# A change to a kernel

A Trainium2 kernel in Tile. Each change is traced through the code before it is run; then its result is given, and at the end why.

## The inputs

From the reference program:

~~~python
D_MODEL = 1024
BATCH = 1
SEQ = 256
DEPTH = 1
MEM_LEN = 256
HEAD_DIM = 128
ATTN_HEADS = 6
ATTN_KV_HEADS = 2
ATTN_GROUP = ATTN_HEADS // ATTN_KV_HEADS
WINDOW = 128
BLOCK = 128
ROPE_DIM = HEAD_DIM // 4
ROPE_THETA = 500000.0
LRU_WIDTH = 768
LRU_BLOCKS = 6
LRU_BLOCK_W = LRU_WIDTH // LRU_BLOCKS
CONV_WIDTH = 4
CONV_LEFT = CONV_WIDTH // 2
LRU_C = 8.0
MEM_HEADS = 4
N_BRANCH = 3
PEER_HEADS = 8
PEER_KEYS = 128
PEER_EXPERTS = PEER_KEYS * PEER_KEYS
PEER_QDIM = 256
PEER_HALF = PEER_QDIM // 2
PEER_TOPK = 16
PEER_CHUNK = 128
EPS = 1e-6
NEG_INF = -1e30
ATTN_Q_W = ATTN_HEADS * HEAD_DIM
ATTN_KV_W = ATTN_KV_HEADS * HEAD_DIM
MEM_Q_W = MEM_HEADS * HEAD_DIM
GATE_W = N_BRANCH * D_MODEL
IN_W = ATTN_Q_W + 2 * ATTN_KV_W + 2 * LRU_WIDTH + MEM_Q_W + GATE_W
DEPTH_2 = 2
CHUNK = 64
HEAD_DIM_2 = 64
N_MIX_HEADS = D_MODEL // HEAD_DIM_2
SELF_HEADS = N_MIX_HEADS - MEM_HEADS
SWA_KV_HEADS = 3
SWA_GROUP = SELF_HEADS // SWA_KV_HEADS
WINDOW_CHUNKS = WINDOW // CHUNK
def setup_inputs(seed=0):
    out = dict(first_inputs(seed))
    for name, value in second_inputs(seed + 1).items():
        if name != "x":
            out[name + "_2"] = value
    return out
def setup_inputs(seed=0):
    import zlib
    import numpy as np
    out = dict(_drawn_inputs(seed))
    spreads = {}
    factors = {'g_mix': 2.704,
     'g_mem': 7.698,
     'gate_b': 7.988,
     'attn_sink': 64.0,
     'lru_br': 22.965,
     'lru_bi': 16.587,
     'attn_sinks_2': 8.0,
     'b_router_2': 6.066,
     'g_ffn': 8.0}
    for name, (base, spread) in spreads.items():
        noise = np.random.default_rng([zlib.crc32(name.encode()), seed]).standard_normal(out[name].shape)
        drawn = base * np.exp(spread * noise) if base else spread * noise
        out[name] = __import__('jax').numpy.asarray(drawn.astype(out[name].dtype))
    for name, factor in factors.items():
        out[name] = (out[name] * factor).astype(out[name].dtype)
    return out
~~~

## The kernel

This version passes the check below. Parts that the changes do not touch are left out, as marked.

~~~python
from contextlib import ExitStack
import numpy as np
import concourse.bass as bass
import concourse.tile as tile
from concourse import mybir
F32 = mybir.dt.float32
FR = mybir.dt.float32r
BF = mybir.dt.bfloat16
HF = mybir.dt.float16
I32 = mybir.dt.int32
U32 = mybir.dt.uint32
AF = mybir.ActivationFunctionType
# ... lines 13 to 16 left out
D = 1024
# ... lines 18 to 21 left out
NE = 8
# ... lines 23 to 36 left out
def constants():
# ... lines 38 to 64 left out
    return {k: np.ascontiguousarray(v, dtype=np.float32) for k, v in parts.items()}
def layout(a):
    c = np.ascontiguousarray
    d = {}
    d["x"] = a["x"][0].reshape(2, 128, D).transpose(1, 0, 2)
    d["mem"] = a["mem"][0].reshape(2, 128, D).transpose(1, 0, 2)
# ... lines 71 to 85 left out
    d["w_o"] = a["w_out"][0].reshape(8, 128, D)
# ... lines 87 to 90 left out
    d["w_vt"] = a["peer_v"][0].reshape(128, 128, D)
    for l in range(2):
# ... lines 93 to 95 left out
        d[f"w_o2{l}"] = a["w_out_2"][l].reshape(8, 128, D)
# ... lines 97 to 105 left out
    wo = a["w_ffn_out_2"][0].reshape(NF, 1, 128, D)
# ... lines 107 to 109 left out
    d["w_e"] = np.concatenate([wi, wo], 2).reshape(NE * 66, 128, 1024)
# ... lines 111 to 119 left out
    d.update({"c_" + k: v for k, v in constants().items()})
    return {k: c(v) for k, v in d.items()}
class Stream:
    def __init__(self, nc, pool, nraw, nhl):
        self.nc = nc
        self.items, self.pos, self.nl, self.ns = [], 0, 0, 0
        self.raws, self.split, self.held = {}, {}, None
        self.clock = 0
        self.still, self.lag, self.late = False, False, []
        self.free = {"raw": [], "hl": []}
        self.extend(pool, nraw, nhl, None, "b")
    def extend(self, pool, nraw, nhl, limit, tag):
        for i in range(nraw):
            self.free["raw"].append((-1, limit, pool, f"raw{tag}{i}"))
        for i in range(nhl):
            self.free["hl"].append((-1, limit, pool, f"w{tag}{i}"))
    def add(self, key, ap, lo=0, hi=None):
        for i in range(lo, ap.shape[0] if hi is None else hi):
            self.items.append((key, ap[i], ap.shape[2]))
    def end(self, key):
        return max(i for i, t in enumerate(self.items) if t[0] == key) + 1
# ... lines 141 to 147 left out
    def _give(self, kind, f):
        self.clock += 1
        if f[1] is None or self.pos < f[1]:
            self.free[kind].append((self.clock,) + f[1:])
    def _load(self):
        f = self._slot("raw", self.nl)
        if f is None:
            return False
        key, ap, n = self.items[self.nl]
# ... lines 157 to 161 left out
    def split_(self):
# ... lines 163 to 166 left out
        key, ap, n = self.items[j]
# ... lines 168 to 170 left out
        self.nc.scalar.activation(h[:, :n], r[:, :n], AF.Copy)
        self.late.append((h, l, r, n, rf))
# ... lines 173 to 177 left out
    def lows(self, most=99):
        for h, l, r, n, rf in self.late[:most]:
            self.nc.vector.tensor_sub(l[:, :n], r[:, :n], h[:, :n].bitcast(F32))
            self._give("raw", rf)
        self.late = self.late[most:]
    def load(self):
        did = False
        while self.nl < len(self.items) and self._load():
            did = True
        return did
    def ahead(self):
        if not self.still:
            self.lows()
        while True:
            did = self.load()
# ... lines 193 to 196 left out
    def spare(self):
        assert self.nl == len(self.items)
        f = self._slot("raw", self.nl - 1)
# ... lines 200 to 204 left out
    def keep(self, key):
        assert self.items[self.pos][0] == key, (self.items[self.pos][0], key)
# ... lines 207 to 216 left out
        h, l, self.held = self.keep(key)
# ... lines 218 to 251 left out
class Pools(ExitStack):
    def __exit__(self, *e):
        super().__exit__(None, None, None)
        return False
def program(ctx, tc, A, out, dbg=None, stop=None, force=False):
    nc = tc.nc
    V, T, G, E = nc.vector, nc.scalar, nc.gpsimd, nc.tensor
    def dump(name, ap):
        if dbg is not None and name in dbg:
# ... lines 261 to 264 left out
    def pool(stack, name, bufs=1, side=None):
        kw = {} if side is None else {"side": side}
        return stack.enter_context(tc.tile_pool(name=name, bufs=bufs, reuse_waits="tile", **kw))
    const = pool(ctx, "const")
    strm = pool(ctx, "strm")
    psum = ctx.enter_context(tc.tile_pool(name="psum", bufs=4, space=PSUM))
    resid = pool(ctx, "resid")
    small = pool(ctx, "small", 3)
    x1d = ctx.enter_context(tc.tile_pool(name="dram", bufs=1, space=bass.MemoryType.DRAM)).tile([128, 2, D], F32, name="x1d")
    ctx.enter_context(tc.manual_schedule())
    st = Stream(nc, strm, 5, 3)
# ... lines 276 to 285 left out
    def mm(p, a, b, s, e):
        E.matmul(p, a, b, start=s, stop=e)
    def mm_fm(p, h, l, xh, xl, s, e):
        mm(p, h, xh, s, False)
        mm(p, h, xl, False, False)
        mm(p, l, xh, False, e)
    def mm_tm(p, h, l, xh, xl, s, e):
        mm(p, xh, h, s, False)
        mm(p, xh, l, False, False)
        mm(p, xl, h, False, e)
    def warm(n, src=None):
        if n:
            p = pa()
            b = (ident if src is None else src).bitcast(BF)
            for _ in range(n):
                mm(p[:, :256], b[:, :128], b[:, :256], True, True)
    def split_to(h, l, src):
        T.activation(h, src, AF.Copy)
        V.tensor_sub(l, src, h.bitcast(F32))
# ... lines 305 to 316 left out
    def fm_tile(p, blk, nk, xh, xl, first=False):
        if first:
            b = [blk() for _ in range(nk)]
            for i, (w, x) in enumerate(((0, xh), (0, xl), (1, xh))):
                for k in range(nk):
                    mm(p, b[k][w], x[:, k], i + k == 0, i == 2 and k == nk - 1)
# ... lines 323 to 332 left out
                if i == 0:
                    yield
            evac(m, p)
            yield
    def lin_tm(key, nk, kk, n, xh, xl, accs, evac=None):
        accs = accs()
        for k in range(nk):
            if k % kk == 0:
                h, l = st.take(key)
            for tt in range(2):
                for p, c0, cn in accs[tt]:
                    s = slice((k % kk) * n + c0, (k % kk) * n + c0 + cn)
                    t = slice(tt * 128, tt * 128 + 128)
                    mm_tm(p, h[:, s], l[:, s], xh[:, k, t], xl[:, k, t], k == 0, k == nk - 1)
            if k == nk - 1 and evac is not None:
                evac(accs)
            if k % kk == kk - 1:
                yield
    def tail_tm(key, nk, R, xh, xl, acc, after, first=True, need=None):
        def one(t, k, h, l, ns=(0, 1)):
            ts = slice(t * 128, t * 128 + 128)
            for n in ns:
                mm_tm(acc[t][n], h[:, HS[n]], l[:, HS[n]], xh(k)[:, ts], xl(k)[:, ts], first and k == 0, k == nk - 1)
        if not acc:
            acc.extend([pb(), pb()] for _ in range(2))
        for k in range(nk - R):
            if need is not None:
                need(k)
            h, l = st.take(key)
            for t in range(2):
                one(t, k, h, l)
            yield
        held = [st.keep(key) for _ in range(R)]
        yield from halves(held, lambda t, n, i, h, l: one(t, nk - R + i, h, l, (n,)), after)
    def halves(held, one, after):
        for t in range(2):
            for n in range(2):
                for i, (h, l, f) in enumerate(held):
                    one(t, n, i, h, l)
                    if t and n:
                        st.free_hl(f)
                    if i == 1:
                        yield
                after(t, n)
                yield
# ... lines 378 to 384 stand in the diff
        for half in range(2):
            p = pa()
            for i in range(4):
                k = half * 4 + i
                E.transpose(p[:, i * 128:i * 128 + 128], src[:, k * 128:k * 128 + 128], ident)
            pv = p.rearrange("p (k t) -> p k t", k=4)
            h, l = xh[:, half * 4:half * 4 + 4, s], xl[:, half * 4:half * 4 + 4, s]
            T.activation(h, pv, AF.Copy)
            low = lambda l=l, pv=pv, h=h: V.tensor_sub(l, pv, h.bitcast(F32))
            if later is None:
                low()
            else:
                later.append(low)
    def call(fs):
        for f in fs:
            f()
    def rsqrt_ops(v, n, s=1.0):
        ymt = small.tile([128, 4, 2], F32, name="rs")
        yi = ymt[:, 3].bitcast(I32)
        y, m, t = (ymt[:, i, :n] for i in range(3))
        y0 = yi[:, :n].bitcast(F32)
        def square(c):
            if n == 1:
                return [lambda: V.scalar_tensor_tensor(m, c, v, c, op0=OP.mult, op1=OP.mult)]
            return [lambda: V.tensor_mul(m, c, c), lambda: V.tensor_mul(m, m, v)]
        ops = [lambda: V.tensor_scalar(yi[:, :n], v.bitcast(I32), -0.5, 1597463007.0, op0=OP.mult, op1=OP.add)]
        ops += square(y0)
        ops += [lambda: V.scalar_tensor_tensor(y, m, -3.0, y0, op0=OP.add, op1=OP.mult)]
        ops += square(y)
        ops += [lambda: V.tensor_scalar(t, m, -0.1875 / 16 * s, 0.625 / 4 * s, op0=OP.mult, op1=OP.add),
                lambda: V.tensor_mul(t, t, m),
                lambda: V.scalar_tensor_tensor(y, t, -0.9375 * s, y, op0=OP.add, op1=OP.mult)]
        return y, ops
    def rsqrt(v, n, s=1.0):
        y, ops = rsqrt_ops(v, n, s)
        call(ops)
        return y
    def spread(ops, others):
        others = list(others)
        for f in ops:
            f()
            if others:
                others.pop(0)()
        call(others)
    def rms_a(src, junk, n, ss, acc=None):
# ... lines 430 to 432 left out
        T.activation(junk[:, s], src[:, s], AF.Square, accum_out=ss[:, n:n + 1])
    def rms_b(src, ss, g, dst):
        v = small.tile([128, 1], F32, name="rv")
        V.tensor_scalar(v, ss[:, 0:1], ss[:, 1:2], D * 1e-6, op0=OP.add, op1=OP.add)
        r = rsqrt(v, 1, D ** 0.5)
        for s in HS:
            V.scalar_tensor_tensor(dst[:, s], src[:, s], r[:, :1], g[:, s], op0=OP.mult, op1=OP.mult)
# ... lines 440 to 482 left out
    def rms_acc(x, junk, acc):
        def a(t, n, hold):
            if n == 0:
                hold[t] = small.tile([128, 2], F32, name="ss")
            rms_a(x[:, t], junk[t], n, hold[t], acc[t])
# ... lines 488 to 495 left out
        V.tensor_scalar(q, e, 2.0, None, op0=OP.add)
# ... lines 497 to 502 left out
        V.scalar_tensor_tensor(p, p, 1.0, s, op0=OP.add, op1=OP.mult)
        V.tensor_scalar(p, p, 2.0, None, op0=OP.mult)
# ... lines 505 to 532 left out
    def rope(qt, m0, n, perm, C, Sn, tmp):
        p = pa()
        mm(p[:, :n * 256], perm, flat(qt[:, m0:m0 + n]), True, True)
# ... lines 536 to 540 left out
    def attention(tp, heads, lag=2):
        ps, P, PT, po = {}, {}, {}, {}
        def segs(hd):
            return [(0, 128), (128, 256)] if hd.get("tri") else [(0, 256), (256, 256)]
        def s1(h):
# ... lines 546 to 548 left out
            for qt in range(2):
                o, w = segs(hd)[qt]
                mm(p[:, o:o + w], q[:, qt * 128:qt * 128 + 128], k[:, :w], True, hd["mode"] != "fox")
                if hd["mode"] == "fox":
                    sel, nc_ = hd["ncum"]
                    mm(p[:, o:o + w], sel[:, hd["i"]:hd["i"] + 1].to_broadcast([128, 128]), nc_[:, :w], False, True)
# ... lines 555 to 604 left out
        def s4(h):
# ... lines 606 to 610 left out
            for n_, (qt, kt) in enumerate(blocks):
                E.transpose(p[:, n_ * 128:n_ * 128 + 128], es[qt][:, kt * 128:kt * 128 + 128], ident)
            t = tp.tile([128, 512], F32, name="pt", bufs=2)
            if h % 2:
                T.activation(t[:, :W], p[:, :W], AF.Copy)
# ... lines 616 to 618 left out
        def s5(h):
            t = PT.pop(h)
            hd = heads[h]
            if hd["first"]:
                po[0] = pa()
            p = po[0][hd["base"]:hd["base"] + hd["d"], :256]
            mm(p, hd["v"](0), t[:, :256], True, False)
            if hd.get("tri"):
                mm(p[:, 128:], hd["v"](1), t[:, 256:384], False, True)
            else:
                mm(p, hd["v"](1), t[:, 256:], False, True)
            if hd["last"]:
                hd["finish"](hd["i"], po[0][:, :256])
        at, i, n = [], 0, 0
        while n < len(heads) or (at and i <= at[-1] + lag + 1):
            if n < len(heads) and heads[n].get("ready", lambda: True)():
                s1(n)
                s2(n)
                at.append(i)
# ... lines 638 to 642 left out
            yield
    ORDER = (6, 7, 0, 1, 2, 3, 4, 5)
    st.add("xl", A["w_xl"])
    st.add("kvk", A["w_kvk"])
    st.add("kvv", A["w_kvv"])
    st.add("qk", A["w_qk"], 6, 8)
    st.add("v", A["w_v"])
    st.add("qk", A["w_qk"], 0, 6)
    st.add("qm", A["w_qm"])
    st.add("gl", A["w_gl"])
    for t, m in (("g", 0), ("g", 1), ("p", 0), ("g", 2), ("p", 1), ("g", 3), ("p", 2), ("p", 3)):
        st.add("mrg", A["w_mrg"], m * 10 + (0 if t == "g" else 6), m * 10 + (6 if t == "g" else 10))
    st.add("wo", A["w_o"])
    st.add("pq", A["w_pq"])
    st.add("u", A["w_u"])
    st.add("vt", A["w_vt"])
    st.add("kv0k", A["w_kv2k0"])
    st.add("kv0v", A["w_kv2v0"])
    st.add("s", A["w_s"], 8, 10)
    st.add("s", A["w_s"], 6, 8)
    st.add("s", A["w_s"], 0, 2)
    st.add("sv", A["w_sv"])
    st.add("s", A["w_s"], 2, 6)
    for k in ORDER:
        st.add("wo20", A["w_o20"], k, k + 1)
    st.add("kv1k", A["w_kv2k1"])
    LAG = 4
    for m in range(NF):
        st.add("ffn", A["w_ffn"], 3 * m, 3 * m + 2)
        if m >= LAG:
            q = m - LAG
            st.add("ffn", A["w_ffn"], 3 * q + 2, 3 * q + 3)
    for q in range(NF - LAG, NF):
        st.add("ffn", A["w_ffn"], 3 * q + 2, 3 * q + 3)
    st.add("kv1v", A["w_kv2v1"])
    st.add("f", A["w_f"], 12, 14)
    st.add("f", A["w_f"], 6, 8)
    st.add("fv", A["w_fv"])
    for m in (0, 8, 2, 10, 4):
        st.add("f", A["w_f"], m, m + 2)
    for k in ORDER:
        st.add("wo21", A["w_o21"], k, k + 1)
    for n in range(NE * 11 + 1):
        if n < NE * 11:
            st.add("e", A["w_e"], n * 6, n * 6 + 4)
# ... lines 688 to 702 stand in the diff
        qk = pA.tile([128, 8, 256], F32, name="qk")
        va = pA.tile([128, 2, 256], F32, name="va")
        qm = pA.tile([128, 4, 256], F32, name="qm")
        km = misc[:, 0:1024].rearrange("p (m t) -> p m t", m=4)
        vm = misc[:, 1024:2048].rearrange("p (a b) -> p a b", a=2)
        mt = misc.rearrange("p (a b) -> p a b", a=2)
        catH = pA.tile([128, 16, 256], FR, name="catH")
        catL = pA.tile([128, 16, 256], FR, name="catL")
        mh, ml = catH[:, 8:16], catL[:, 8:16]
        vec = pA.tile([128, 24 + 24 + 6 + 36], F32, name="vec")
        lw = pA.tile([128, 24, 128], F32, name="lw")
        lwf = flat(lw)
        gts = [lwf[:, i * 1536:i * 1536 + 1536].rearrange("p (b m t) -> p b m t", b=3, m=2) for i in range(2)]
        phl = Pools()
        pha.push(lambda *e: phl.close())
        pl = pool(phl, "pl")
        xpad = pl.tile([128, 6, 260], F32, name="xpad")
        xc = pl.tile([128, 6, 256], F32, name="xc")
        rg = pl.tile([128, 2, 6, 256], F32, name="rg")
        ig = pl.tile([128, 2, 6, 256], F32, name="ig")
        gl = pl.tile([128, 6, 256], F32, name="gl")
        tz = [flat(xpad)[:, :1536].rearrange("p (a b) -> p a b", a=6), pl.tile([128, 6, 256], F32, name="tz")]
        rgf = rg.rearrange("p a b c -> p (a b c)")
        igf = ig.rearrange("p a b c -> p (a b c)")
        gB = [rgf[:, 0:1024], rgf[:, 1024:2048]]
        hn = [igf[:, 0:1024], igf[:, 1024:2048], igf[:, 2048:3072], rgf[:, 2048:3072]]
        nc.sync.dma_start(xt[:, 0], A["x"][:, 0])
        nc.scalar.dma_start(gB[0], rows(A["gmix"], D))
        nc.sync.dma_start(xt[:, 1], A["x"][:, 1])
        ident = load_const(const, "ident", nc.scalar)
        V.memset(qk[:, 0], 0.0)
        warm(40, qk[:, 0])
        st.load()
        nc.gpsimd.dma_start(vec, A["vec"])
        sinkb = pA.tile([128, 6], F32, name="sinkb")
        nc.gpsimd.dma_start(sinkb, rows(A["sink"], 6))
        C, Sn, rope_work = rope_tables(pA, A["pos"], 0, flat(gl), "ra")
        perm = load_const(pA, "perma")
        iota = load_const(const, "iota")
        G.memset(xpad[:, :, 0:2], 0.0)
        G.memset(xpad[:, :, 258:260], 0.0)
        ss = small.tile([128, 2, 2], F32, name="ss2")
        for t in range(2):
            for n, s in enumerate(HS):
                T.activation(hn[2][:, s], xt[:, t, s], AF.Square, accum_out=ss[:, t, n:n + 1])
        for i in range(2):
            nc.scalar.dma_start(mt[:, i], A["mem"][:, i])
        nc.scalar.dma_start(gB[1], rows(A["gmem"], D))
        for t in range(2):
            rms_b(xt[:, t], ss[:, t], gB[0], hn[t])
        st.still = True
# ... lines 754 to 758 left out
        st.still = False
# ... lines 760 to 765 left out
        def ev_xl(m, p):
            T.activation(xpad[:, m:m + 2, 2:258], p.rearrange("p (m t) -> p m t", m=2), AF.Copy)
# ... lines 768 to 787 left out
        def lru():
# ... lines 789 to 798 left out
            for d in range(2):
                for kind, dst, b in ((0, rg, br), (1, ig, bi)):
                    for h in range(0, 6, 2):
                        p = pa()
                        for i in range(2):
                            mm(p[:, i * 256:i * 256 + 256], lw[:, (d * 2 + kind) * 6 + h + i], xc[:, h + i], True, True)
                        for i in range(2):
                            c = d * 6 + h + i
                            T.activation(dst[:, d, h + i], p[:, i * 256:i * 256 + 256], AF.Sigmoid, bias=b[:, c:c + 1])
# ... lines 808 to 845 left out
            for q in (slice(0, 3), slice(3, 6)):
# ... lines 847 to 850 left out
                split_to(catH[:, 6:12][:, q], catL[:, 6:12][:, q], ig[:, 0, q])
                yield
        def copy_to(dst):
            return lambda m, p: T.activation(flat(dst[:, m:m + 2]), p, AF.Copy)
        later, gl_in = [], []
        def ev_gl(m, p):
            T.activation(flat(gl[:, m:m + 2]), p, AF.Copy)
            gl_in.append(m)
        def ev_qk(m, p):
            T.activation(flat(qk[:, m:m + 2]), p, AF.Copy)
            later.append(lambda: rope(qk, m, 2, perm, C, Sn, tmpA))
        def ev_kvv(accs):
            for t in range(2):
                T.activation(vm[:, t], accs[t][0][0], AF.Copy)
        def ev_v(accs):
            for t in range(2):
                T.activation(va[:, t], accs[t][0][0], AF.Copy)
# ... lines 868 to 882 left out
        def fin(o):
            return lambda h, p: split_to(catH[:, o + h], catL[:, o + h], p)
        heads = []
        for h in range(6):
            heads.append(dict(q=qk[:, h], k=qk[:, 6 + h // 3], v=(lambda kt, h=h: va[:, kt, (h // 3) * 128:(h // 3) * 128 + 128]),
                              base=0, d=128, first=True, last=True, i=h, finish=fin(0), mode="win",
                              scale=128.0 ** -0.5, mask=wmask, sinkb=sinkb))
        for h in range(4):
            heads.append(dict(q=qm[:, h], k=km[:, h], v=(lambda kt, h=h: vm[:, kt, h * 128:h * 128 + 128]),
                              base=0, d=128, first=True, last=True, i=h, finish=fin(12), mode="mem", scale=128.0 ** -0.5))
# ... lines 893 to 906 left out
        phl.close()
# ... lines 908 to 912 left out
        st.extend(p1, 1, 2, st.end("wo"), "m")
        def proj(mp):
# ... lines 915 to 926 left out
            split_to(flat(mgH[:, mp * 2:mp * 2 + 2]), flat(mgL[:, mp * 2:mp * 2 + 2]), gf[:, 0])
# ... lines 928 to 934 left out
        nc.gpsimd.dma_start(gB, rows(A["gffn"], D))
# ... lines 936 to 941 left out
    ph1, ph0 = Pools(), Pools()
    ctx.push(lambda *e: ph1.close())
    ctx.push(lambda *e: ph0.close())
    act = [None, pool(ph1, "pR", side="right").tile([128, 64, 256], F32, name="act1")]
    act[0] = pool(ph0, "pL").tile([128, 64, 256], F32, name="act0")
    idT = misc[:, 0:768].rearrange("p (a b) -> p a b", a=3)
# ... lines 948 to 984 left out
    def routing():
        V.tensor_copy(io16, iota[:, :16, None].to_broadcast([128, 16, 16]))
        for tt in range(2):
# ... lines 988 to 991 left out
            for c in range(4):
                p = pa()
                for i in range(4):
                    hp = c * 4 + i
                    mm(p[:, i * 128:i * 128 + 128], qf[:, hp, t], keys[:, hp], True, True)
                for i in (0, 2):
                    hs = [c * 4 + i, c * 4 + i + 1]
                    yield from top16([p[:, (i + q) * 128:(i + q) * 128 + 128] for q in range(2)],
                                     [tv[:, h] for h in hs], [tu[:, h] for h in hs])
# ... lines 1001 to 1044 left out
            T.activation(idT[:, :, t], p[:, :384].rearrange("p (a b) -> p a b", a=3), AF.Copy)
            yield
    st.lag = True
    rt = routing()
    weave(lin_fm("pq", range(0, 16, 2), XH, XL, lambda m, p: T.activation(flat(qf[:, m:m + 2]), p, AF.Copy)),
# ... lines 1050 to 1063 left out
    io8 = misc[:, 768:1280].bitcast(HF).rearrange("p (a b) -> p a b", b=8)
    ib = misc[:, 1280:1536].bitcast(HF).rearrange("p (a b) -> p a b", a=2)
    gp = misc[:, 1536:1792].bitcast(HF).rearrange("p (a b) -> p a b", a=2)
# ... lines 1067 to 1072 left out
    ohc = [ap.bitcast(HF).rearrange("p (q k t) -> p q k t", q=2, t=8) for ap in (xt[:, 1, 0:512], misc[:, 0:512])]
    ohb = [xt[:, 1, i:i + 256].bitcast(HF).rearrange("p (k t) -> p k t", t=8) for i in (512, 768)]
    def g_phase(half):
# ... lines 1076 to 1085 left out
        for n in range(32):
# ... lines 1087 to 1091 left out
            for i in range(8):
                for q in range(2):
                    mm(p[:, i * 64:i * 64 + 64], a[:, :, i], c[:, q, :, i], q == 0, q == 1)
# ... lines 1095 to 1098 left out
    def v_parts(half):
        done = set()
        def need(k):
            for q in (k, k + 1):
                if q < 32 and q not in done:
                    done.add(q)
                    s = (q % 4) * 2
                    split_to(XH[:, s:s + 2], XL[:, s:s + 2], act[half][:, q * 2:q * 2 + 2])
        return need
    def v_phase(half, R, after):
        need = v_parts(half)
        def part(X):
            def f(k):
                need(k // 2)
                return X[:, k % 8]
            return f
        if half == 0:
            vacc.extend([[pb(), pb()] for _ in range(2)])
        for k in range(64 - R):
            need(k // 2)
            h, l = st.take("vt")
            for t in range(2):
                v_mm(half, k, t, h, l)
            yield
        if R:
            held = [st.keep("vt") for _ in range(R)]
            for k in range(64 - R, 64):
                need(k // 2)
            yield from halves(held, lambda t, n, i, h, l: v_mm(half, 64 - R + i, t, h, l, (n,)), after)
    def v_mm(half, k, t, h, l, ns=(0, 1)):
        ts = slice(t * 128, t * 128 + 128)
        for n in ns:
            mm_tm(vacc[t][n], h[:, HS[n]], l[:, HS[n]], XH[:, k % 8, ts], XL[:, k % 8, ts],
                  half == 0 and k == 0, half == 1 and k == 63)
    g0, g1 = g_phase(0), g_phase(1)
    weave(u_phase(1), (g0, 1.05))
    run(g0)
    dump("act0", act[0])
    weave(v_phase(0, 0, None), (g1, 1.04))
    run(g1)
    nc.gpsimd.dma_start(xt, x1d)
    ph0.close()
    st.extend(pool(ctx, "strmc"), 2, 1, len(st.items), "c")
    phd = Pools()
    ctx.push(lambda *e: phd.close())
    c3_ = pool(phd, "c3")
    phs = Pools()
    ctx.push(lambda *e: phs.close())
    st.extend(pool(phs, "strmd"), 0, 2, st.end("kv1v"), "d")
    phm = Pools()
    ctx.push(lambda *e: phm.close())
    pm2 = pool(phm, "pm2")
    phg = Pools()
# ... lines 1152 to 1158 stand in the diff
    fmask = load_const(c3_, "fmask")
    permb = load_const(c3_, "permb")
    sink2 = c3_.tile([128, 12], F32, name="sink2")
    nc.gpsimd.dma_start(sink2, rows(A["sink2"], 12))
    mh2 = pm2.tile([128, 8, 256], FR, name="mh2")
    ml2 = pm2.tile([128, 8, 256], FR, name="ml2")
    m2 = misc.rearrange("p (k t) -> p k t", k=8)
    nc.gpsimd.dma_start(m2, A["mem2"])
    def prepare():
        for _ in range(8):
            yield
        rope_work2()
        yield
        for i in range(4):
            s = slice(i * 2, i * 2 + 2)
            split_to(mh2[:, s], ml2[:, s], m2[:, s])
            yield
    def fm_x(t, later=None):
        to_fm(xt[:, t], t, XH, XL, later)
    prep_ = prepare()
    weave(v_phase(1, 4, boundary(rms_acc(xt, (junk, junk), vacc), lambda t, ss: rms_b(xt[:, t], ss, gB0, xt[:, t]), fm_x,
                                 (lambda: kvm_k(0, mh2, ml2), lambda: kvm_v(0, mh2, ml2)), 0)), (prep_, 0.5))
# ... lines 1181 to 1186 stand in the diff
    ctx.push(lambda *e: phx.close())
# ... lines 1188 to 1193 stand in the diff
    ln_load(0)
    dump("xb", xt[:, 0])
    phase_end("peer")
    def ln_after(acc, nxt, fill=(), idle=0):
        def b(t, st_):
            ln_b(xt[:, t], st_, gBt, bBt)
            if t and nxt is not None:
                ln_load(nxt)
        return boundary(ln_acc(xt, acc), b, fm_x, fill, idle)
    RT = 4
    def mix_out(key, cH, cL, acc, done, att, after):
        def need(k):
            while ORDER[k] not in done:
                next(att)
# ... lines 1208 to 1217 stand in the diff
        p2 = pool(ph, "p2")
        t2 = pool(ph, "t2", 2)
        qs = p2.tile([128, 10, 256], F32, name="qs")
        vs = p2.tile([128, 2, 256], F32, name="vs")
        kx = p2.tile([128, 256], F32, name="kx")
        cH = p2.tile([128, 8, 256], FR, name="cH")
        cL = p2.tile([128, 8, 256], FR, name="cL")
        ready, done = set(), set()
        def ev_s(m, p):
            T.activation(flat(qs[:, m:m + 2]), p, AF.Copy)
            if m < 8:
                later.append(lambda: rope(qs, m, 2, permb, C2, Sn2, t2))
            if m == 6:
                later.append(swap_k)
            later.append(lambda: ready.update((m, m + 1)))
        def swap_k():
            T.activation(kx[64:128], qs[0:64, 6], AF.Copy)
            T.activation(kx[0:64], qs[64:128, 6], AF.Copy)
        def ev_sv(accs):
            for t in range(2):
                T.activation(vs[:, t], accs[t][0][0], AF.Copy)
        def kap(g, b):
            if g == 2:
                return qs[b:b + 64, 7]
            if g * 64 == b:
                return qs[b:b + 64, 6]
            return kx[b:b + 64]
        def fin2(o):
            def f(h, p):
                split_to(cH[:, o + h // 2], cL[:, o + h // 2], p)
                done.add(o + h // 2)
            return f
        heads = cross_heads(qs[:, 8:10], 0, finish=fin2(6), ready=lambda: 8 in ready)
        for h in range(12):
            b = (h % 2) * 64
            heads.append(dict(q=qs[b:b + 64, h // 2], k=kap(h // 4, b),
                              v=(lambda kt, h=h: vs[:, kt, (h // 4) * 64:(h // 4) * 64 + 64]), base=b, d=64,
                              first=h % 2 == 0, last=h % 2 == 1, i=h, finish=fin2(0), mode="swa", scale=0.125, tri=True,
                              mask=cmask, sinkb=sink2, ready=lambda h=h: 6 in ready and h // 2 in ready))
        att_ = attention(t2, heads)
        acc = []
        tail = mix_out("wo20", cH, cL, acc, done, att_, ln_after(acc, 1, (lambda: kvm_k(1, mh2, ml2),), 0))
        main = chain(lin_fm("s", (8,), XH, XL, ev_s), lin_fm("s", (6,), XH, XL, ev_s), lin_fm("s", (0,), XH, XL, ev_s),
                     lin_tm("sv", 8, 4, 256, XH, XL, acc1(256), ev_sv),
# ... lines 1262 to 1269 left out
    with Pools() as ph:
        p2 = pool(ph, "p2", 2)
# ... lines 1272 to 1278 left out
        for m in range(NF):
# ... lines 1280 to 1286 left out
            split_to(*gq[m], sg)
# ... lines 1288 to 1291 left out
        held = [st.keep("ffn") for _ in range(LAG)]
# ... lines 1293 to 1295 left out
    phm.close()
    phs.close()
    phase_end("ffn")
    with Pools() as ph:
        p2 = pool(ph, "p2")
        t2 = pool(ph, "t2", 2)
        pc = pool(phx, "pc", side="right")
        st.extend(pool(phx, "strmx", side="right"), 0, 2, st.end("wo21"), "x")
# ... lines 1304 to 1313 left out
        split_to(wfH, wfL, wf)
# ... lines 1315 to 1322 left out
        def forget():
# ... lines 1324 to 1337 left out
            T.activation(ncum[0:12], lp, AF.Copy)
# ... lines 1339 to 1347 left out
        def ev_f(m, p):
            T.activation(flat(qf[:, m:m + 2]), p, AF.Copy, scale=0.125 if m < 6 else 1.0)
            ready.update((m, m + 1))
        def ev_fv(accs):
            for t in range(2):
                T.activation(vf[:, t, :512], accs[t][0][0], AF.Copy)
                V.tensor_copy(vf[:, t, 512:], accs[t][1][0])
            ready.add("v")
        def fin3(o):
            def f(h, p):
                split_to(cH[:, o + h // 2], cL[:, o + h // 2], p)
# ... lines 1359 to 1361 left out
        for h in range(12):
            b = (h % 2) * 64
            heads.append(dict(q=qf[b:b + 64, h // 2], k=qf[b:b + 64, 6 + h // 2],
                              v=(lambda kt, h=h: vf[:, kt, h * 64:h * 64 + 64]), base=b, d=64,
# ... lines 1366 to 1368 left out
        att_ = attention(t2, heads)
# ... lines 1370 to 1378 left out
    phd.close()
    st.extend(pool(ctx, "strm2"), 10, 0, len(st.items), "e")
    st.load()
# ... lines 1382 to 1387 left out
    split_to(wrH, wrL, wr)
# ... lines 1389 to 1393 left out
    xnH = pr.tile([128, 2, D], FR, name="xnH")
    xnL = pr.tile([128, 2, D], FR, name="xnL")
# ... lines 1396 to 1405 left out
    def logits(t):
# ... lines 1407 to 1409 left out
        for i, (w, x) in enumerate(((wrH, XH), (wrL, XH), (wrH, XL))):
            for k in range(8):
                mm(pl[:8, :128], w[:, k], x[:, k, ts], i + k == 0, i == 2 and k == 7)
        T.activation(xnH[:, t], xt[:, t], AF.Copy)
# ... lines 1414 to 1422 left out
    def choose():
# ... lines 1424 to 1426 left out
            V.max_index(u8[:, t], m8[:, t], l)
            V.tensor_scalar(M1[:, t], iota[:, :8], u8[:, t, 0:1], None, op0=OP.is_equal)
            V.scalar_tensor_tensor(Mk[:, t], iota[:, :8], u8[:, t, 1:2], M1[:, t], op0=OP.is_equal, op1=OP.add)
            V.tensor_scalar(pen[:, t], Mk[:, t], -4096.0, 4096.0, op0=OP.mult, op1=OP.add)
        pt = pa()
        mm(pt[:, 0:8], tri, Mk[:, 0], True, True)
        mm(pt[:, 8:16], ones, Mk[:, 0], True, False)
        mm(pt[:, 8:16], tri, Mk[:, 1], False, True)
        V.tensor_sub(ge[:, 0], m8[:, :, 1], m8[:, :, 0])
        T.activation(ge[:, 1], ge[:, 0], AF.Exp)
        for t in range(2):
            V.tensor_add(pos[:, t], pt[:, t * 8:t * 8 + 8], pen[:, t])
            one_hot(dm0, 0, t)
    def gate():
        V.tensor_scalar(ge[:, 2], ge[:, 1], 1.0, None, op0=OP.add)
        V.tensor_sub(M2, Mk, M1)
        V.reciprocal(ge[:, 2], ge[:, 2])
        V.tensor_mul(ge[:, 3], ge[:, 1], ge[:, 2])
        V.tensor_mul(M1, M1, ge[:, 2, :, None].to_broadcast([128, 2, 8]))
        V.tensor_mul(M2, M2, ge[:, 3, :, None].to_broadcast([128, 2, 8]))
        V.tensor_add(Gt, M1, M2)
    hold = {}
    stat = ln_acc(xt, acc)
    def after(t, n):
        stat(t, n, hold)
        if n == 0:
            return
        if t == 0:
            ln_b(xt[:, 0], hold[0], gBt, bBt)
            return
        st.still = True
        logits(0)
        ln_b(xt[:, 1], hold[1], gBt, bBt)
        logits(1)
        choose()
        st.ahead()
        st.lows(1)
        gate()
        st.still = False
    run(tail)
    dump("ln2", xt[:, 0])
    phase_end("fox")
    phx.close()
    st.lag = False
# ... lines 1471 to 1477 stand in the diff
            if e % 3 == 2:
                return x2
            o = e % 3 * 128
            return [X[:, :, o:o + n * 128] for X in (XH, XL)]
        cnt = p2.tile([128, 1], F32, name="cnt")
        cni = p2.tile([128, 1], I32, name="cni")
        def gather(p, ks, dm):
            for t in range(2):
                mm(p, xnH[:, t, ks], dm[:, t], t == 0, False)
                mm(p, xnL[:, t, ks], dm[:, t], False, t == 1)
        def returns(tp, dm, e, n):
            dt = tp.tile([128, n, 256], FR, name=f"dt{n}")
            sg = tp.tile([128, 2], F32, name="sgt")
            for i in range(n):
                d = dm[:, :, i * 128:i * 128 + 128].bitcast(F32)
                p = pa()
                for t in range(2):
                    E.transpose(p[:, t * 128:t * 128 + 128], d[:, t], ident)
                for t in range(2):
                    mm(p[:, 256:257], d[:, t], Gt[:, t, e + i:e + i + 1], t == 0, t == 1)
                V.tensor_copy(dt[:, i], p[:, :256])
                V.tensor_copy(sg[:, i:i + 1], p[:, 256:257])
                way[e + i] = dt[:, i], sg[:, i:i + 1]
        def dispatch(e):
            if e:
                for t in range(2):
                    one_hot(dm0, e, t)
            if e % 3:
                to = [(rows_of(e), slice(0, 128)), (rows_of(e + 1), slice(128, 256))]
            else:
                to = [(rows_of(e, 2), slice(0, 256))]
            yield
            for k in range(0, 8, 2):
                p = pa()
                for i in range(2):
                    gather(p[:, i * 256:i * 256 + 256], slice((k + i) * 128, (k + i) * 128 + 128), dm0)
                for (gh, glo), c in to:
                    split_to(gh[:, k:k + 2], glo[:, k:k + 2], p.rearrange("p (k s) -> p k s", k=2)[:, :, c])
                if e == 0:
                    st.lows(1)
                yield
            returns(t2, dm0, e, 2)
            yield
        way = {}
        yH, yL = (p2.tile([128, D], FR, name=n) for n in ("yH", "yL"))
        def scaled(e, yp, n, yH, yL):
            sg = way[e][1]
            T.activation(yH[:, HS[n]], yp[n], AF.Copy, scale=sg)
            V.scalar_tensor_tensor(yL[:, HS[n]], yp[n], sg, yH[:, HS[n]].bitcast(F32), op0=OP.mult, op1=OP.subtract)
        def back(e, t, n, yH, yL):
            p = pa()
            d = way[e][0][:, t * 128:t * 128 + 128]
            mm(p, d, yH[:, HS[n]], True, False)
            mm(p, d, yL[:, HS[n]], False, True)
            V.tensor_add(xt[:, t, HS[n]], p, xt[:, t, HS[n]])
        def combine(e, yp):
            for n in range(2):
                scaled(e, yp, n, yH, yL)
            yield
            for t in range(2):
                for n in range(2):
                    back(e, t, n, yH, yL)
                yield
        run(dispatch(0))
        for t in range(2):
            V.tensor_scalar(xt[:, t], xt[:, t], ALPHA, None, op0=OP.mult)
        def overflow():
            p = pa()
            mm(p[:, :8], ones, Mk[:, 0], True, False)
            mm(p[:, :8], ones, Mk[:, 1], False, True)
            V.tensor_reduce(cnt, p[:, :8], axis=AX.X, op=OP.max)
            V.tensor_copy(cni, cnt)
            ET = mybir.EngineType
            rv = nc.values_load(cni[0:1, 0:1], engines=(ET.PE, ET.DVE, ET.Activation, ET.Pool), min_val=0, max_val=256)
            main_way = dict(way)
# ... lines 1553 to 1578 stand in the diff
                            for i in range(2):
                                E.transpose(p[:, i * 128:i * 128 + 128], sl[:, i * 128:i * 128 + 128], ident)
# ... lines 1581 to 1589 stand in the diff
        yps = {}
        def in_mm(e, j, mid):
            gh, glo = rows_of(e)
            p = pa()
            for c in range(4):
                h, l = st.take("e")
                for i in range(2):
                    k = c * 2 + i
                    s = slice(i * 512, i * 512 + 512)
                    mm_tm(p, h[:, s], l[:, s], gh[:, k], glo[:, k], k == 0, k == 7)
                if c == 1 and mid is not None:
                    mid()
            sl = t2.tile([128, 256], F32, name="sl")
            T.activation(sl, p[:, :256], AF.Silu)
            V.tensor_mul(sl, p[:, 256:], sl)
            return sl
        def turn(sl):
            p = pa()
            for i in range(2):
                E.transpose(p[:, i * 128:i * 128 + 128], sl[:, i * 128:i * 128 + 128], ident)
            aH = t2.tile([128, 256], FR, name="aH")
            aL = t2.tile([128, 256], FR, name="aL")
            split_to(aH, aL, p[:, :256])
            return aH, aL
        def out_mm(e, j, a):
            if j == 0:
                yps[e] = [pb(), pb()]
            for i in range(2):
                h, l = st.take("e")
                for n in range(2):
                    f = slice(i * 128, i * 128 + 128)
                    mm_tm(yps[e][n], h[:, HS[n]], l[:, HS[n]], a[0][:, f], a[1][:, f], j + i == 0, j == 10 and i == 1)
        total = [[], []]
        def sums(t):
            for n in range(2):
                total[t].append(pb() if t else pa())
                mm(total[t][n], ident, xt[:, t, HS[n]], True, False)
        pend, last, disp = None, None, None
        for n in range(NE * 11):
            e, j = divmod(n, 11)
            got = []
            if n == NE * 11 - 1:
                sums(0)
            sl = in_mm(e, j, None if last is None else lambda: got.append(turn(last)))
            if n:
# ... lines 1635 to 1645 left out
            last = sl
# ... lines 1647 to 1651 left out
        e, yp = NE - 1, yps.pop(NE - 1)
# ... lines 1653 to 1655 left out
        held = [st.keep("e") for _ in range(2)]
        for n in range(2):
            for i, (h, l, f) in enumerate(held):
                fs = slice(i * 128, i * 128 + 128)
                mm_tm(yp[n], h[:, HS[n]], l[:, HS[n]], a[0][:, fs], a[1][:, fs], False, i == 1)
            scaled(e, yp, n, yH, yL)
        b = [small.tile([128, 2, 6], F32, name="bn") for _ in range(2)]
        for t in range(2):
            for n in range(2):
                d = way[e][0][:, t * 128:t * 128 + 128]
                mm(total[t][n], d, yH[:, HS[n]], False, False)
                mm(total[t][n], d, yL[:, HS[n]], False, True)
# ... lines 1668 to 1680 left out
def kernel(**inputs):
    import concourse.bacc as bacc
    from concourse.bass_utils import run_bass_kernel_spmd
    arrays = layout({k: np.asarray(v) for k, v in inputs.items()})
    nc = bacc.Bacc("TRN2", target_bir_lowering=False, num_devices=1)
    A = {k: nc.dram_tensor(k, v.shape, mybir.dt.from_np(v.dtype), kind="ExternalInput").ap() for k, v in arrays.items()}
    out = nc.dram_tensor("out_0_dram", (S, D), F32, kind="ExternalOutput").ap()
    with tile.TileContext(nc) as tc, ExitStack() as ctx:
        program(ctx, tc, A, out)
    r = run_bass_kernel_spmd(nc, [arrays], core_ids=[0])
    return r.results[0]["out_0_dram"].reshape(1, S, D)
~~~

## The check

Each version is built for the chip and then run in the instruction-level simulator with its race detector on. The run must end, and the outputs must be finite and agree with the reference within bounds. A version can fail by a data race, a semaphore race, a deadlock, NaN or inf, wrong values, a read of memory that it has not written, or a refusal by the build. The simulator fills memory that was never written with NaN and refuses most reads of bytes that still belong to an earlier tile. Tile gives a tile its slot at its first write; tiles of one tag take their slots in the order in which the code first writes them, while other ready work may be reordered; a deadlock over slots is found when the kernel is built. The race detector takes semaphore waits and drains, with what follows from them, as order. Queue order serves between TensorE's matmuls and transposes, except in the row-tile case below; on another engine it does not order a compute instruction's write after an earlier compute instruction's read, whatever the distance. It also counts as data races, when nothing orders them, two engines on one PSUM bank and 32-partition quadrant, reads included; two matmuls from different row tiles of one tiling mode into one bank and quadrant; and two Pool instructions in which different Q7 cores both read or both write the same 16 partitions, the cores being counted from each operand's start partition. A wait on an engine's compute instruction covers its earlier compute instructions. Most reads of SBUF or PSUM bytes last written under another tensor's name are refused, padding included.

## Change 1, to the kernel above

~~~diff
--- before.py
+++ after.py
@@ -378,7 +378,9 @@
     xt = resid.tile([128, 2, D], F32, name="xt")
     XH = resid.tile([128, 8, 256], FR, name="XH")
     XL = resid.tile([128, 8, 256], FR, name="XL")
-    misc = resid.tile([128, 2048], F32, name="misc")
+    phr = Pools()
+    ctx.push(lambda *e: phr.close())
+    misc = pool(phr, "pmisc", side="right").tile([128, 2048], F32, name="misc")
     HS = [slice(0, 512), slice(512, 1024)]
     def to_fm(src, tt, xh, xl, later=None):
         s = slice(tt * 128, tt * 128 + 128)
@@ -688,15 +690,14 @@
         if n:
             st.add("e", A["w_e"], n * 6 - 2, n * 6)
     def kvm_k(l, mh, ml):
-        dst = misc[:, l * 1024:l * 1024 + 512]
+        dst = kv2[l][:, :512]
         yield from lin_fm(f"kv{l}k", (0,), mh, ml, lambda m, p: T.activation(dst, p, AF.Copy))
     def kvm_v(l, mh, ml):
         def ev(accs):
             for t in range(2):
-                T.activation(misc[:, l * 1024 + 512 + t * 256:l * 1024 + 768 + t * 256], accs[t][0][0], AF.Copy)
+                T.activation(kv2[l][:, 512 + t * 256:768 + t * 256], accs[t][0][0], AF.Copy)
         yield from lin_tm(f"kv{l}v", 8, 4, 256, mh, ml, lambda: [[(pa()[:, :256], 0, 256)] for t in range(2)], ev)
-    km2 = [misc[:, l * 1024:l * 1024 + 512].rearrange("p (m t) -> p m t", m=2) for l in range(2)]
-    vm2 = [misc[:, l * 1024 + 512:l * 1024 + 1024].rearrange("p (a b) -> p a b", a=2) for l in range(2)]
+    kv2 = []
     with Pools() as pha:
         pA = pool(pha, "pA")
         tmpA = pool(pha, "tmpA", 2)
@@ -1152,7 +1153,8 @@
     ctx.push(lambda *e: phg.close())
     pg0 = pool(phg, "pg0")
     gB0 = pg0.tile([128, D], F32, name="gB0")
-    junk = pg0.tile([128, D], F32, name="junk")
+    junk = c3_.tile([128, D], F32, name="junk")
+    kv2.append(junk)
     nc.gpsimd.dma_start(gB0, rows(A["gfin"], D))
     C2, Sn2, rope_work2 = rope_tables(c3_, A["pos2"], 1, junk, "rb")
     cmask = load_const(c3_, "cmask")
@@ -1181,6 +1183,7 @@
     run(prep_)
     ph1.close()
     phg.close()
+    phr.close()
     pr = pool(ctx, "pr", side="right")
     tri = load_const(pr, "tri")
     phx = Pools()
@@ -1188,6 +1191,7 @@
     pg = pool(phx, "pg", side="right")
     gBt = pg.tile([128, D], F32, name="gB")
     bBt = pg.tile([128, D], F32, name="bB")
+    kv2.append(pg.tile([128, D], F32, name="kv2"))
     def ln_load(i, gB=gBt, bB=bBt):
         for dst, j in ((gB, 2 * i), (bB, 2 * i + 1)):
             nc.gpsimd.dma_start(dst, rows(A["ln"], D, j))
@@ -1208,10 +1212,12 @@
         return tail_tm(key, 8, RT, lambda k: cH[:, ORDER[k]], lambda k: cL[:, ORDER[k]], acc, after, need=need)
     def cross_heads(qc, l, **kw):
         hs = []
+        km2 = kv2[l][:, :512].rearrange("p (m t) -> p m t", m=2)
+        vm2 = kv2[l][:, 512:].rearrange("p (a b) -> p a b", a=2)
         for h in range(4):
             b = (h % 2) * 64
-            hs.append(dict(q=qc[b:b + 64, h // 2], k=km2[l][b:b + 64, h // 2],
-                           v=(lambda kt, h=h: vm2[l][:, kt, h * 64:h * 64 + 64]), base=b, d=64,
+            hs.append(dict(q=qc[b:b + 64, h // 2], k=km2[b:b + 64, h // 2],
+                           v=(lambda kt, h=h: vm2[:, kt, h * 64:h * 64 + 64]), base=b, d=64,
                            first=h % 2 == 0, last=h % 2 == 1, i=h, mode="mem", scale=0.125, **kw))
         return hs
     with Pools() as ph:
@@ -1471,7 +1477,7 @@
     with Pools() as ph:
         p2 = pool(ph, "p2", side="right")
         t2 = pool(ph, "t2", 2, side="right")
-        st.extend(pool(ph, "strm3"), 5, 0, len(st.items), "f")
+        st.extend(pool(ph, "strm3"), 7, 0, len(st.items), "f")
         st.load()
         x2 = [p2.tile([128, 8, 128], FR, name="X2" + c) for c in "HL"]
         def rows_of(e, n=1):
@@ -1553,26 +1559,27 @@
             with tc.If(rv > (0 if force else 128)):
                 with Pools() as pho:
                     po = pool(pho, "po", 1)
-                    xg = misc[:, :1024].rearrange("p (k s) -> p k s", k=8)
-                    raw = misc[:, 1024:]
-                    def load(e, c):
-                        nc.gpsimd.dma_start(raw, A["w_e"][e * 66 + c])
+                    raw = po.tile([128, 256], F32, name="rawo")
+                    xg = [x.bitcast(F32) for x in x2]
+                    def load(e, c, q):
+                        nc.gpsimd.dma_start(raw, A["w_e"][e * 66 + c][:, q * 256:q * 256 + 256])
                     for e in range(NE):
                         one_hot(dm0, e, 0, 128, 1)
                         one_hot(dm0, e, 1, 128, 1)
                         for k in range(8):
                             p = pa()[:, :128]
                             gather(p, slice(k * 128, k * 128 + 128), dm0[:, :, :128])
-                            V.tensor_copy(xg[:, k], p)
+                            split_to(x2[0][:, k], x2[1][:, k], p)
                         returns(po, dm0, e, 1)
                         yp = [pb(), pb()]
                         for j in range(11):
                             p = pa()
-                            for c in range(4):
-                                load(e, j * 6 + c)
-                                for i in range(2):
-                                    mm(p, xg[:, c * 2 + i], raw[:, i * 512:i * 512 + 512], c + i == 0, c + i == 4)
-                            sl = po.tile([128, 256], F32, name="slo")
+                            for k in range(8):
+                                for q in range(2):
+                                    load(e, j * 6 + k // 2, k % 2 * 2 + q)
+                                    for i in range(2):
+                                        mm(p[:, q * 256:q * 256 + 256], xg[i][:, k], raw, k + i == 0, k + i == 8)
+                            sl = t2.tile([128, 256], F32, name="sl")
                             T.activation(sl, p[:, :256], AF.Silu)
                             V.tensor_mul(sl, p[:, 256:], sl)
                             p = pa()
@@ -1581,9 +1588,9 @@
                             gT = po.tile([128, 256], F32, name="gTo")
                             V.tensor_copy(gT, p[:, :256])
                             for i in range(2):
-                                load(e, j * 6 + 4 + i)
-                                for n in range(2):
-                                    mm(yp[n], gT[:, i * 128:i * 128 + 128], raw[:, n * 512:n * 512 + 512],
+                                for q in range(4):
+                                    load(e, j * 6 + 4 + i, q)
+                                    mm(yp[q // 2][:, q % 2 * 256:q % 2 * 256 + 256], gT[:, i * 128:i * 128 + 128], raw,
                                        j + i == 0, j == 10 and i == 1)
                         run(combine(e, yp))
             way.update(main_way)
~~~

### Trace

1. The hunks, in order.
 - `misc` (8 KiB per partition) moves from `resid` to a right-side pool `pmisc` in a closable stack `phr`.
 - `kvm_k` and `kvm_v` write `kv2[l]` instead of `misc`; the global `km2`/`vm2` views go.
 - `junk` (4 KiB) moves from `pg0` to `c3_` and becomes `kv2[0]`.
 - `phr.close()` follows `phg.close()`.
 - `kv2[1]` is a new 4 KiB tile in `pg`, in stack `phx`.
 - `cross_heads` builds its views from `kv2[l]`.
 - `strm3` has 7 raw slots instead of 5.
 - The overflow branch: `raw` becomes [128,256] in `po`, `xg` becomes the `x2` pair seen as F32, `sl` comes from `t2`, and the matmuls are cut to 256 columns.

2. Right-side stack order. `pmisc` opens first, then `pR` (`act1`). At the boundary come `ph1.close()`, `phg.close()` (left) and `phr.close()`, and then `pr` opens on the right. The closes on the right are last in, first out. The later `ctx.push` callback closes an empty stack. Nothing is pinned above `pmisc`.

3. Who still reads `misc` after the close? The printed users are `km`, `vm`, `mt`, `idT`, `io8`, `ib`, `gp`, `ohc` and `m2`. `m2` is last, read by `split_to(mh2[:, s], ml2[:, s], m2[:, s])` in `prepare`, and `run(prep_)` stands before the close. The overflow's `xg` and `raw` are rewritten. Lines left out cannot be judged.

4. `kv2[0]` bytes. `junk` has three writers: the work of `rope_tables`, the `Square` outputs of `rms_acc(xt, (junk, junk), vacc)`, and then `kvm_k(0)`/`kvm_v(0)`. Could a scratch write fall after the keys are stored? `rope_work2()` is the ninth step of `prepare`, woven at 0.5 into about 60 steps of `v_phase`, so it is early. The squares come in `after(t, n)` for (0,0), (0,1), (1,0), (1,1). The fills are handed to `boundary`, whose body is left out. If the fills start after the statistics of t=1, the keys survive; the printed lines do not show otherwise. All these are tile accesses with tracked dependencies, so no race arises either way.

5. `kv2[1]`. `kvm_k` is a generator, so `kv2[l]` is read at its first step. The l=0 entry is appended before the boundary; l=1 is appended beside `gBt`, before `ln_after(acc, 1, (lambda: kvm_k(1, ...)...` runs. Keys fill columns 0:512; values fill 512:768 and 768:1024. The views `[:, :512]` and `[:, 512:]` match. `phx.close()` comes after `run(tail)` of the fox layer. `kv2[0]` in `c3_` lives until `phd.close()`, past its only reader in layer 0.

6. Space. While `act[1]` lives, `misc` and `junk` merely change pools: 0 net. In the later layers −8192 for `misc`, +4096 for `junk`, +4096 for `kv2[1]`: 0. In the last phase −8192 and +2×4096 for two raws: 0. In the branch `rawo` is +1024 and `slo` is −1024, while `sl` already exists in `t2`. No peak grows.

7. Two more raw slots let two more loads be issued ahead by `st.load()`; the limit is `len(st.items)`, so the order of takes is unchanged. Nothing waits on a slot that another waiter holds.

8. Overflow operands. `x2` is used by `rows_of(e)` only for e % 3 == 2. `dispatch(0)` takes `rows_of(0, 2)`, the columns 0:256 of `XH`/`XL`, so `x2` holds nothing if the branch stands before the expert loop, as its position in the text suggests. `split_to(x2[0][:, k], x2[1][:, k], p)` writes all 8 k before the reads. Both matmul operands read as F32, and high plus low gives the gathered row. Weight slices: for k, q the chunk is `k // 2` and the column `(k % 2 * 2 + q) * 256`, equal to the old i*512 + q*256. The `raw` rewrite after each pair of matmuls is one tile under tracking. ScalarE and VectorE read PSUM legally.

9. Overflow accumulation flags. `p = pa()` is one 2 KiB bank; `mm(p[:, q * 256:q * 256 + 256], xg[i][:, k], raw, k + i == 0, k + i == 8)`.
 - k=0, q=0, i=0: start; bits of columns 0:256 set. i=1 adds.
 - k=0, q=1, i=0: k+i is 0 again, so start. The Trainium skill's PSUM page states that a `first_mm` matmul clears the bits of the whole 2 KiB bank on the quadrants it writes. Columns 0:256 lose their bits.
 - k=1, q=0, i=0: no start, bits clear, so it overwrites. The k=0 term of the gate half is lost.
 - k=4 and k=7 add properly.
 So the 256 gate columns lack one eighth of the contraction.

10. The output half repeats it: `yp[q // 2][:, q % 2 * 256:...]` with start at j+i == 0. At j=0, i=0 the q=1 start clears q=0's bits in bank `yp[0]`, and q=3's start clears q=2's in `yp[1]`. At i=1 those quarters overwrite, losing the first row block. The old code wrote each bank in one 512-column matmul and had no such interleaving. On a chip the result is finite and wrong whenever the branch runs.

11. Does the branch run? `kernel` calls `program(ctx, tc, A, out)`, so `force` is False and the test is `rv > 128`, `cnt` being the largest number of tokens on one expert. There are 256 tokens with two choices over 8 experts: the mean is 64, and the branch needs twice that. `b_router_2` is scaled by 6.066, which tilts the choice, but its base size and the router weights are not printed. A count over 128 needs half of all tokens to take one expert. This cannot be settled from the printed lines; a moderate bias leaves it below. The instructions are still built, and they are legal.

12. Weighing. The fault of steps 9 and 10 is certain if taken and dormant otherwise; on a chip it would show as finite wrong values. The second risk is the order of `junk` squares against `kvm_k(0)` in step 4. The riskiest access on the main path is the keys in `junk`, which `c3_` keeps alive to `phd.close()`. The expectation is that the branch stays untaken and the version passes, with wrong values as the alternative.

Verdict before the run: it passes the check (chance of passing: 66 in 100).

### Result

The version deadlocked.

~~~text
DeadlockException: Deadlock detected!
Tile sl_18170 (needed by I-18047, BassTileConditionalBlock from kernel.py::1559) is waiting for a slot of tag 'sl' (without tag= or offset=, a tile's tag is its name) of pool 't2' (bufs=2); only 1 of that tag's slots is held (by sl_18010), but this control-flow block can't start until as many are free as its body uses.
Tile rawc1_25195 (needed by I-25196, InstDMACopy from kernel.py::158) is waiting for a slot of tag 'rawc1' (without tag= or offset=, a tile's tag is its name) of pool 'strmc' (bufs=1); all of that tag's slots are held by rawc1_17681.
If the tiles on a line above must be live at the same time, raise bufs= for their tag or give some of them another tag.
  line 1695, in kernel: with tile.TileContext(nc) as tc, ExitStack() as ctx:
~~~

## Trying a fix

The first line says that the conditional block of line 1559 wants its `sl` slots in `t2` (bufs=2) all free, while sl_18010 holds one. The change renamed the branch's `slo` in `po` to `sl` in `t2`. In the expert loop `last = sl` keeps a tile for a later `turn(last)`; that use likely follows the overflow call, so it waits for the block. The second line, rawc1_25195 behind rawc1_17681 in `strmc`, likely follows: the stalled stream frees no raw. The branch needs a slot of its own. `po` supplies it: `sl` is last read by the transposes before `gT` is written, so both can share `gTo` without the 1024 bytes of a separate `slo`. The start flags of steps 9 and 10 are mended too.

~~~diff
--- before.py
+++ after.py
@@ -1579,6 +1579,6 @@
                                     load(e, j * 6 + k // 2, k % 2 * 2 + q)
                                     for i in range(2):
-                                        mm(p[:, q * 256:q * 256 + 256], xg[i][:, k], raw, k + i == 0, k + i == 8)
-                            sl = t2.tile([128, 256], F32, name="sl")
+                                        mm(p[:, q * 256:q * 256 + 256], xg[i][:, k], raw, k + i + q == 0, k + i == 8)
+                            sl = po.tile([128, 256], F32, name="gTo")
                             T.activation(sl, p[:, :256], AF.Silu)
                             V.tensor_mul(sl, p[:, 256:], sl)
@@ -1592,5 +1592,5 @@
                                     load(e, j * 6 + 4 + i, q)
                                     mm(yp[q // 2][:, q % 2 * 256:q % 2 * 256 + 256], gT[:, i * 128:i * 128 + 128], raw,
-                                       j + i == 0, j == 10 and i == 1)
+                                       j + i + q % 2 == 0, j == 10 and i == 1)
                         run(combine(e, yp))
             way.update(main_way)
~~~

The block no longer asks for any `t2` slot, so the tile kept in `last` cannot hold it back. `sl` and `gT` alternate in one `gTo` slot, each dead before the next first write, and `po` grows by nothing. Each bank now gets one start; its other half finds clear bits and overwrites. The remaining risk is a later fault that the deadlock hid, chiefly `x2` holding live rows where the branch is called, or the `junk` order of step 4. Chance of passing: 77 in 100.

The patched version passed the check.

The run confirms that with `sl` off `t2` the block no longer deadlocks. Where the call stands, and that the `rawc1` line follows from it, were guesses at left-out lines. The start-flag hunks were not tested alone. The patched version was not run on a chip. The patch cures the fault; `sl` and `gT` now take turns in one slot, and a separate name in `po` would avoid that for 1024 bytes.

## Why change 1 failed

The message states the rule: a control-flow block cannot start until as many slots of a tag are free as its body uses. The body creates 8 × 11 = 88 tiles of the tag, so it uses both slots. Before the change the branch took this scratch, `slo`, from a pool opened inside the block, so the block asked nothing of `sl` in `t2`.

On a chip. The build stops while the instructions are being ordered, so no program exists and nothing reaches a chip.

The trace in hindsight. Step 7 said "Nothing waits on a slot that another waiter holds" after looking only at the raw slots. Step 6 met the changed tag and treated it as space: "`sl` already exists in `t2`". Neither asked which `sl` is live when the block begins. Step 11 ended with "The instructions are still built, and they are legal"; the slot deadlock stops the build whether or not the branch would be taken. Step 12 weighed the branch only by the values it would compute.

Step 8 placed the branch before the expert loop, but `def overflow():` is only a definition. From `yps = {}` to the loop every line is printed and none calls it. Any call inside the loop after `in_mm` meets a live `sl` awaiting `turn`. A call after `sums(0)`, which stands before the last `in_mm`, would come too late, since it has already read `xt[:, 0]`.

Steps 9 and 10 named a second fault, a start on one 256-column part that clears the bank's bits for the other. By the Trainium skill's PSUM page it stands in the failing version, and the patched version gives each bank one start. Nothing printed shows that the branch was taken, so the pass proves neither that fault nor its repair. Nor does it settle whether `x2` holds live rows where the branch is called, a condition that step 8 left open.

To carry over. When a tile inside a control-flow block, such as a `tc.If` body, is moved to a pool and tag shared with code outside, count the slots the body uses and list the tiles of that tag still live at the call. They must fit in `bufs` together if the outer tile's last read has to come after the block, by a dependency or, as here, by the written order that `manual_schedule` keeps.
